# A change to a kernel

A Trainium2 kernel in raw Bass. Each change is traced through the code before it is run; then its result is given, and at the end why.

## The inputs

From the reference program:

~~~python
D_MODEL = 1024
BATCH = 1
SEQ = 256
DEPTH = 1
GRID_W = 64
CTX_LEN = 256
N_BRANCH = 3
BRANCH_WIDTH = D_MODEL // 2
POOL_WINDOWS = (2, 4, 8, 16)
POOL_GROUPS = len(POOL_WINDOWS)
POOL_GROUP_DIM = BRANCH_WIDTH // POOL_GROUPS
DIFF_HEAD_DIM = 64
DIFF_HEADS = BRANCH_WIDTH // (2 * DIFF_HEAD_DIM)
DIFF_V_DIM = 2 * DIFF_HEAD_DIM
DIFF_QK_WIDTH = DIFF_HEADS * 2 * DIFF_HEAD_DIM
DIFF_V_WIDTH = DIFF_HEADS * DIFF_V_DIM
ROPE_AXIS_FREQS = DIFF_HEAD_DIM // 4
ROPE_THETA = 10000.0
Q_BLOCK = 128
RWKV_HEAD = 64
RWKV_HEADS = BRANCH_WIDTH // RWKV_HEAD
RWKV_WIDTH = RWKV_HEADS * RWKV_HEAD
DECAY_LORA = 64
AAA_LORA = 64
GATE_LORA = 128
RWKV_SPLITS = (RWKV_WIDTH, RWKV_WIDTH, RWKV_WIDTH, 2 * DECAY_LORA, 2 * AAA_LORA, GATE_LORA)
RWKV_IN = 3 * RWKV_WIDTH + 2 * DECAY_LORA + 2 * AAA_LORA + GATE_LORA
IN_SPLITS = (BRANCH_WIDTH, DIFF_QK_WIDTH, DIFF_QK_WIDTH, DIFF_V_WIDTH, RWKV_IN, N_BRANCH * D_MODEL)
N_GROUPS = 4
EXPERTS_PER_GROUP = 8
TOP_K = 2
N_MOD = 6
def setup_inputs(seed=0):
    out = dict(first_inputs(seed))
    for name, value in second_inputs(seed + 1).items():
        if name != "x":
            out[name + "_2"] = value
    return out
def setup_inputs(seed=0):
    import zlib
    import numpy as np
    out = dict(_drawn_inputs(seed))
    spreads = {}
    factors = {'norm1_g': 2.801,
     'pool_scale': 2.903,
     'q_norm_g': 6.383,
     'k_norm_g': 5.819,
     'lambda_qk': 8.0,
     'subln_g': 4.424,
     'decay_w2': 4.473,
     'aaa_a2': 3.102,
     'k_k': 3.183,
     'gn_w': 6.814,
     'gn_b': 7.977,
     'mla_q_norm_2': 8.0,
     'mla_kv_norm_2': 8.0,
     'na_rel_bias_2': 28.394,
     'swa_sinks_2': 56.404}
    for name, (base, spread) in spreads.items():
        noise = np.random.default_rng([zlib.crc32(name.encode()), seed]).standard_normal(out[name].shape)
        drawn = base * np.exp(spread * noise) if base else spread * noise
        out[name] = jnp.asarray(drawn.astype(out[name].dtype))
    for name, factor in factors.items():
        out[name] = (out[name] * factor).astype(out[name].dtype)
    return out
~~~

## The kernel

This version passes the check below. Parts that the changes do not touch are left out, as marked.

~~~python
import math
from contextlib import ExitStack
import numpy as np
import concourse.bass as bass
from concourse import mybir
F32 = mybir.dt.float32
U32 = mybir.dt.uint32
I32 = mybir.dt.int32
ALU = mybir.AluOpType
ACT = mybir.ActivationFunctionType
AX = mybir.AxisListType.X
P = 128
D = 1024
KD = D // P
SEQ = 256
CTX = 256
T = CTX + SEQ
LAT = slice(CTX, T)
# ... lines 19 to 23 left out
CH = 64
NCH = T // CH
NE, NG, EPG = 32, 4, 8
SLOTS = 64
# ... lines 28 to 35 left out
TILE = 2048
UPT = TILE // P
RING = 6
# ... lines 39 to 59 left out
def constants():
    eye = np.eye(P, dtype=np.float32)
    i, j = np.arange(P)[:, None], np.arange(P)[None, :]
    c = {}
    c["ident"] = eye
    c["ones"] = np.ones((P, P), np.float32)
    c["blk"] = (i // 64 == j // 64).astype(np.float32)
    c["cos64"], c["sin64"], c["perm64"] = _rope(32, 64)
    c["cos32"], c["sin32"], c["perm32"] = _rope(16, 32)
# ... lines 69 to 81 stand in the diff
    q, k = np.arange(SEQ)[:, None], np.arange(SEQ)[None, :]
    far = np.where(np.abs(q - k) <= 128, 0.0, NEG).astype(np.float32)
    c["swa"] = np.concatenate([far[:P], far[P:]], 1)
    c["number"] = np.arange(P, dtype=np.float32)[:, None]
    cnt = []
    for w in POOL_WINDOWS:
        lo = np.clip(np.arange(SEQ) - w // 2, 0, SEQ - 1)
        hi = np.clip(np.arange(SEQ) + w // 2 - 1, 0, SEQ - 1)
# ... lines 90 to 92 left out
def offsets(widths):
    out, at = {}, 0
# ... lines 95 to 99 left out
CONST_WIDTHS = [(n, v.shape[1]) for n, v in constants().items() if n not in LATE]
CONST_AT, CONST_W = offsets(CONST_WIDTHS)
# ... lines 102 to 110 left out
SW_W = max(SW1_W, SW2_W)
# ... lines 112 to 127 left out
class Side:
    def __init__(self, nc, eng, name, full, back, chain, reads, named):
        self.nc, self.eng, self.name = nc, eng, name
        self.full, self.back, self.chain = full, back, chain
        self.reads, self.named = reads, named
        self.n_back = self.n_chain = self.n_read = 0
        self.own = {}
        self.base, self.it, self.step = {}, None, {}
    def at(self, key, value):
        if self.it is None or key not in self.step:
            return value
        return value + self.it * self.step[key]
    def take(self):
        bank, n = self.reads[self.n_read]
        self.n_read += 1
        self.eng.wait_ge(self.full, self.at("full", n))
        return bank
    def gives(self, ins):
        ins.then_inc(self.back, 1)
        self.n_back += 1
        self.eng.wait_ge(self.back, self.at("back_" + self.name, self.n_back))
    def given(self, ins):
        ins.then_inc(self.back, 1)
        self.n_back += 1
    def does(self, ins):
        ins.then_inc(self.chain, 1)
        self.n_chain += 1
        self.eng.wait_ge(self.chain, self.at("chain_" + self.name, self.n_chain))
    def signals(self, ins, name):
        sem = self.named(name)
        ins.then_inc(sem, 1)
        self.own[name] = self.own.get(name, 0) + 1
        self.eng.wait_ge(sem, self.at(name, self.own[name]))
def build(nc, dram, out):
    with ExitStack() as ctx:
        def sb(name, cols, dt=F32):
            return ctx.enter_context(nc.sbuf_tensor(name, [P, cols], dt))
        sems = {}
        def S(name):
            if name not in sems:
                sems[name] = ctx.enter_context(nc.semaphore(name))
            return sems[name]
        ring = sb("ring", RING * TILE)
# ... lines 171 to 173 left out
        con = sb("con", CONST_W)
        sw = sb("sw", SW_W)
# ... lines 176 to 187 left out
        MX, LM, GNC = 148, 80, 96
        neglam = small[:, LM + 4:LM + 5]
# ... lines 190 to 196 stand in the diff
            o, w = CONST_AT[name]
            return con[:, o:o + w]
# ... lines 199 to 201 left out
        def region(base, cols, pattern=None, **kw):
            v = arena[:, base:base + cols]
            return v.rearrange(pattern, **kw) if pattern else v
        slots_x = [ring[:, i * TILE:(i + 1) * TILE] if i < RING else region(EXTRA + (i - RING) * TILE, TILE)
                   for i in range(BODY)]
        id2 = C("eye64")
# ... lines 208 to 210 left out
        full, chain = S("product_complete"), {n: S(f"{n}_step") for n in ("act", "dve")}
        back = {n: S(f"{n}_gave_back") for n in ("act", "dve")}
        ring_full = [S(f"weights_in_{i}") for i in range(RING)]
        full_x, back_x = S("expert_product_complete"), {n: S(f"{n}_gave_back_expert") for n in ("act", "dve")}
        ring_x = [S(f"expert_weights_in_{i}") for i in range(BODY)]
        ORDER = ("act", "dve", "dve", "dve", "dve", "dve", "act", "act", "act", "dve", "dve", "act")
# ... lines 217 to 222 left out
        reads = {"act": [], "dve": []}
        tile_free = []
# ... lines 225 to 239 left out
        LW = region(0, 4096, "p (x t) -> p x t", x=8)
        AG = region(4096, 4096, "p (x t) -> p x t", x=8)
        ARL = region(8192, 4096, "p (x c n) -> p x c n", x=8, c=4)
        ARC = region(12288, 2048, "p (x c n) -> p x c n", x=8, c=4)
        u_r = region(14336, 1024, "p (j t) -> p j t", j=4)
        u_k = region(15360, 2048, "p (j t) -> p j t", j=4)
        u_v = region(17408, 2048, "p (j t) -> p j t", j=4)
        u_w, u_a, u_g = region(19456, 512), region(19968, 512), region(20480, 256)
        KK = region(20736, 2048, "p (j t) -> p j t", j=4)
        TMP = 22784
# ... lines 250 to 267 stand in the diff
        ysq = region(9216, 1024, "p (x n) -> p x n", x=16)
        sig = region(0, 6 * 256, "p (x t) -> p x t", x=6)
# ... lines 270 to 315 left out
        dstd = region(ATT + 5120, 1024, "p (h t) -> p h t", h=4)
        RKs = region(19456, 1024, "p (j t) -> p j t", j=4)
# ... lines 318 to 326 stand in the diff
            return dict(p=at(1024 * (u % 3)), t=at(3072 + 1024 * (u % 2)),
                        nm=small[:, MX + 8 * (u % 4):MX + 8 * (u % 4) + 2],
# ... lines 329 to 331 left out
        def pair(u, base, qk, nk, pv, to, bias=None, sink=None, comb=False, need=()):
            return dict(work(u, base), qk=qk, nk=nk, pv=pv, out=to, bias=bias, sink=sink, comb=comb, need=need)
        HALF = (slice(0, 64), slice(64, 128))
# ... lines 335 to 370 left out
        def barrier(side, name, k):
            me = side if isinstance(side, str) else side.name
            eng = {"pe": nc.tensor, "act": nc.scalar, "dve": nc.vector}[me]
            if me != "pe":
                if side.n_back:
                    eng.wait_ge(side.back, side.n_back)
# ... lines 377 to 379 left out
            for other in ("pe", "act", "dve"):
                if other != me:
# ... lines 382 to 390 stand in the diff
                    return v
# ... lines 392 to 401 stand in the diff
                b, reader = j
# ... lines 403 to 410 stand in the diff
                        pe.wait_ge(st["back"][w], at("back_" + w, gave[w]))
            def unit(n=1):
                u = st["unit"]
                t, o = divmod(u, UPT)
                assert o + n <= UPT
                if o == 0:
                    pe.wait_ge(st["ring"][t % len(st["ring"])], at("tile", 16 * (t // len(st["ring"]) + 1)))
# ... lines 418 to 424 left out
            def mm(o, l, r, start, stop, **kw):
                return nc.tensor.matmul(o, l, r, start=start, stop=stop, **kw)
            def phase(k):
                if st["n"]:
                    pe.wait_ge(full, st["n"])
# ... lines 430 to 436 left out
            def modulation(x, of, cond, flush=True):
# ... lines 438 to 449 left out
                if k < KD - 1:
                    last.then_inc(full, 1)
# ... lines 452 to 489 left out
            def attention(name, pairs):
                n = len(pairs)
                turned = {}
                scored[name] = []
                for u in range(n + 3):
                    if u < n:
                        it = pairs[u]
                        for sem, count in it["need"]:
                            pe.wait_ge(S(sem), count)
# ... lines 499 to 589 left out
            for x in range(8):
# ... lines 591 to 600 left out
                src = q_in[:, x, :] if x < 4 else k_in[:, x - 4, LAT]
# ... lines 602 to 642 left out
            def quad(o, l, r, start=True, stop=True):
                for hh in range(2):
                    h = slice(64 * hh, 64 * hh + 64)
                    last = mm(o[h], l[h], r[h], start, stop)
# ... lines 647 to 774 stand in the diff
            for half in range(2):
                j = job("dve")
                b = banks[j[0]][:, :].rearrange("p (j c n) -> p j c n", j=2, c=4)
                for j2 in range(2):
                    for c in range(4):
                        last = quad(b[:, j2, c, :], ysum[:, c, 2 * half + j2, :], id2)
# ... lines 781 to 825 left out
            pe.wait_ge(S("counted"), 1)
# ... lines 827 to 864 left out
            marks["gathered"] = dict(gave)
            drained()
            n_rounds = rounds(pe)
            outer = (dict(st), dict(gave))
# ... lines 869 to 875 stand in the diff
                    j = job(reader)
                    for t in range(tiles):
                        ws = [[unit(4) for _ in range(4)] for x in range(2)]
                        for k in range(4):
                            for x in range(2):
                                c = (4 * t + k) * PAIR + SLOTS * x
                                last = mm(banks[j[0]][SLOTS * x:SLOTS * (x + 1), :], src[:, c:c + SLOTS], ws[x][k],
                                          t + k == 0, 4 * t + k == 4 * tiles - 1)
                        if t < tiles - 1:
                            last.then_inc(st["full"], 1)
# ... lines 886 to 890 left out
                pe.wait_ge(st["back"]["dve"], at("back_dve", marks["expert"]["dve"]))
                scatter(0)
                two_experts("dve", hte, 2)
                product = gave["dve"]
                scatter(1)
                pe.wait_ge(st["back"]["dve"], at("back_dve", product))
# ... lines 897 to 900 left out
                turned = gave["act"]
                pe.wait_ge(S("selected"), it + 2)
                gather(0)
                pe.wait_ge(st["back"]["act"], at("back_act", turned))
# ... lines 905 to 910 left out
                gather(1)
            assert st["n"] == 2 * PER["n"] and len(free_x) == BODY
# ... lines 913 to 919 stand in the diff
            scatter(1)
            drained("dve")
# ... lines 922 to 963 left out
            for who in up:
                pe.wait_ge(back[who], up[who])
# ... lines 966 to 992 left out
            for x in range(9):
                src = okk[:, LAT] if x == 8 else oq[:, x, :]
# ... lines 995 to 1015 left out
        def _(act):
# ... lines 1017 to 1020 left out
            act.dma_start(con[:, 0:2 * P], dram["con"][:, 0:2 * P]).then_inc(S("params_in"), 16)
            act.dma_start(arena[:, ATT:ATT + 4096], dram["xin"]).then_inc(S("x_in"), 16)
            act.dma_start(con[:, 2 * P:CONST_W], dram["con"][:, 2 * P:CONST_W]).then_inc(S("tables_in"), 16)
            act.wait_ge(S("params_in"), 32)
            def norm(name, sq, cols, after=None, lead=0):
                n = cols.stop - cols.start
                for k in range(KD):
                    if after:
                        act.wait_ge(back["dve"], marks[after]["dve"] + k + 1)
# ... lines 1030 to 1032 left out
            def modulate(name, cols, shift):
                for k in range(KD):
                    if name != "n1":
                        act.wait_ge(S("scaled_" + name), k + 1)
                    for x in ((0, 1) if cols.start == 0 else (0,)):
# ... lines 1038 to 1040 left out
                        ins = f(A[:, k, seg], A[:, k, seg], ACT.Identity, bias=bias, scale=sc)
# ... lines 1042 to 1079 left out
            act.wait_ge(back["act"], a.n_back)
            norm("n1", sq_t, slice(0, T))
            act.dma_start(sw[:, 0:SW1_W], dram["sw1"]).then_inc(S("small_in"), 16)
# ... lines 1083 to 1093 left out
            for x in range(8):
                n = SEQ if x < 4 else T
                src = q_in[:, x, :] if x < 4 else k_in[:, x - 4, :]
                if x >= 2:
                    act.wait_ge(S("qk_normed"), x - 1)
                act.wait_ge(back["act"], a.n_back)
# ... lines 1100 to 1130 left out
            for x in range(8):
                act.wait_ge(S("cumulated"), x + 1)
                f(dch[:, x, :], tots[:, x, :], ACT.Exp, scale=LOG_DECAY)
                f(e1, cumt, ACT.Exp, scale=LOG_DECAY)
                f(e2, e4, ACT.Exp, scale=LOG_DECAY)
                a.signals(f(e3, cumt, ACT.Exp, scale=-LOG_DECAY), "exps")
                if x in (2, 5, 7):
# ... lines 1138 to 1162 stand in the diff
            barrier(a, "", 3)
            for i in range(3 * KD):
# ... lines 1165 to 1167 left out
                a.given(f(sig[:, i % 6, :], b[:, 0:SEQ], ACT.Sigmoid))
            norm("n2", sq_m, LAT, after="res_n2")
# ... lines 1170 to 1204 left out
            act.dma_start(sw[:, 0:SW2_W], dram["sw2"]).then_inc(S("small_in"), 16)
            act.dma_start(arena[:, 20480:22528], dram["xin2"]).then_inc(S("x2_in"), 16)
            copies(KD, lambda k: H[:, k, 0:CTX])
            act.wait_ge(back["act"], a.n_back)
# ... lines 1209 to 1215 left out
            for x in range(3):
                src = pq[:, x, :] if x < 2 else ckv
# ... lines 1218 to 1236 left out
            def ffn(n, name):
                for g in range(FT):
                    if g >= 2:
                        act.wait_ge(back["dve"], marks[name]["dve"] + g - 1)
# ... lines 1241 to 1260 left out
            act.wait_ge(back["act"], a.n_back)
# ... lines 1262 to 1264 left out
        def _(dve):
# ... lines 1266 to 1268 left out
            ADD, SUB, MUL, MAX, EQ = ALU.add, ALU.subtract, ALU.mult, ALU.max, ALU.is_equal
# ... lines 1270 to 1390 left out
            def unit_keys(jt):
                dve.wait_ge(back["act"], marks["keys_rooted"][jt])
# ... lines 1393 to 1396 left out
            def shift(m):
                b = v.take()
                if m < 4:
                    dst, src = u_r[:, m, :], b[:, 0:SEQ]
                elif m == RW_G:
                    dst, src = u_g, b[:, LAT]
                else:
                    dst = (u_k[:, m - 4, :] if m < 8 else u_v[:, m - 8, :] if m < 12 else u_w if m == RW_W else u_a)
                    src = b[:, :]
# ... lines 1406 to 1412 left out
            for x in range(8):
                n = SEQ if x < 4 else T
                src = q_in[:, x, :] if x < 4 else k_in[:, x - 4, :]
                lat = q_in[:, x, :] if x < 4 else k_in[:, x - 4, LAT]
                r = rs2[:, x % 2, 0:n]
                dve.wait_ge(back["act"], marks["qk_rooted"][x])
# ... lines 1419 to 1435 left out
            for h in range(4):
                dve.wait_ge(back["act"], marks["diffnorm"]["act"] + h + 1)
# ... lines 1438 to 1444 left out
            dve.wait_ge(back["act"], marks["lora"]["act"] + 16)
# ... lines 1446 to 1452 left out
            for x in range(8):
# ... lines 1454 to 1458 left out
                if d == 0:
                    ins = tt(e4, cumt, lw, SUB)
                else:
                    v.does(tt(l3, tots[:, x, :].unsqueeze(2).broadcast_to((P, NCH, CH)), c3, SUB))
                    ins = tt(cumt, e4, lw, ADD)
# ... lines 1464 to 1482 left out
            def modulate_later():
                x = next(later)
                if x <= ADA:
                    modulation(x, mod2a, Q("mod_b0", 0, 96))
                else:
                    modulation(x - ADA, mod2b, Q("mod_b1", 0, 96))
            for step in range(NCH):
# ... lines 1490 to 1533 stand in the diff
            b16 = lambda z: z.unsqueeze(2).broadcast_to((P, 16, 64))
            v.does(V.tensor_reduce(mean, y16, AX, ADD))
# ... lines 1536 to 1542 left out
            for half in range(2):
                b = v.take()[:, :].rearrange("p (j t) -> p j t", j=2)
                for x in range(2):
                    jt = 2 * half + x
                    ins = ts(rwo[:, jt, :], b[:, x, :], Q("gn_w", jt), Q("gn_b", jt), MUL, ADD)
# ... lines 1548 to 1554 left out
            for m in range(KD):
                for n in range(3):
                    i = 3 * m + n
                    b = v.take()
                    dve.wait_ge(back["act"], marks["merge"]["act"] + i + 1)
                    s_ = sig[:, i % 6, :]
                    v.gives(tt(s_, s_, b[:, 0:SEQ], MUL))
                    if n == 0:
                        ins = V.tensor_copy(merged[:, m, :], s_)
                    else:
                        ins = tt(merged[:, m, :], merged[:, m, :], s_, ADD)
                    v.signals(ins, "branch_mixed")
            def residual(m, part, cols, x=None):
# ... lines 1568 to 1580 left out
                dve.wait_ge(back["dve"], v.n_back)
# ... lines 1582 to 1587 left out
            for i in range(2):
# ... lines 1589 to 1614 left out
                o1, o2 = r8[:, 112:144], r8[:, 144:176]
# ... lines 1616 to 1828 left out
    two = lambda a, b: np.stack([col(a), col(b)], 2).reshape(P, -1)
# ... lines 1830 to 1860 left out
    con = constants()
# ... lines 1862 to 1876 left out
~~~

## The check

Each version is built for the chip and then run in the instruction-level simulator with its race detector on. The run must end, and the outputs must be finite and agree with the reference within bounds. A version can fail by a data race, a semaphore race, a deadlock, NaN or inf, wrong values, a read of memory that it has not written, or a refusal by the build. The simulator fills memory that was never written with NaN and refuses most reads of bytes that still belong to an earlier tile.

## Change 1, to the kernel above

~~~diff
--- before.py
+++ after.py
@@ -69,13 +69,13 @@
     c["restart"] = np.tile((np.arange(T) % CH != 0).astype(np.float32), (P, 1))
     a, b = (np.arange(P) % 64)[:, None], np.arange(64)[None, :]
     bd = (a // 32 == b // 32)
-    for d in range(2):
-        before = a < b if d == 0 else a > b
-        upto = a <= b if d == 0 else a >= b
-        after = a > b if d == 0 else a < b
-        c[f"mB{d}"] = np.concatenate([before & bd, upto], 1).astype(np.float32)
-        c[f"mK{d}"] = np.concatenate([before, upto], 1).astype(np.float32)
-        c[f"mA{d}"] = np.concatenate([after & bd, after & ~bd], 1).astype(np.float32)
+    order = [(a < b, a <= b, a > b), (a > b, a >= b, a < b)]
+    for d, (early, upto, late) in enumerate(order):
+        c[f"mB{d}"] = np.concatenate([early & bd, upto], 1).astype(np.float32)
+    for d, (early, upto, late) in enumerate(order):
+        c[f"mK{d}"] = np.concatenate([early, upto], 1).astype(np.float32)
+    for d, (early, upto, late) in enumerate(order):
+        c[f"mA{d}"] = np.concatenate([late & bd, late & ~bd], 1).astype(np.float32)
     c["eye64"] = (a == b).astype(np.float32)
     c["tri"] = (i < j).astype(np.float32)
     c["iota"] = np.tile(np.arange(SLOTS, dtype=np.float32), (P, 1))
@@ -190,7 +190,9 @@
         c0t = small[:, 128:143]
         oneka = small[:, 144:148]
         negsink = small[:, 64:80]
-        banks = [ctx.enter_context(nc.psum_tensor(f"bank{i}", [P, 512], F32)) for i in range(8)]
+        psum = ctx.enter_context(nc.psum_tensor("bank", [P, 8 * 512], F32))
+        banks = [psum[:, 512 * i:512 * (i + 1)] for i in range(8)]
+        twin = [psum[:, 1024 * i:1024 * (i + 1)].rearrange("p (d n) -> p d n", d=2) for i in range(3)]
         H = Ht[:, :].rearrange("p (k t) -> p k t", k=KD)
         A = At[:, :].rearrange("p (k t) -> p k t", k=KD)
         def C(name):
@@ -250,18 +252,19 @@
         cumt, e1, e2, e3, e4 = (region(TMP + 512 * i, 512) for i in range(5))
         dch = small[:, 0:64].rearrange("p (x c) -> p x c", x=8)
         g_out = A[:, 0:4, 0:CTX]
-        SC = {}
-        for d, spans in enumerate((((15360, 2048), (19456, 1280)), ((20736, 2048), (22784, 2560)))):
-            o, o2 = spans[0][0], spans[1][0]
-            SC[d] = dict(
-                BM=region(o, 512, "p (j n) -> p j n", j=4), KM=region(o + 512, 512, "p (j n) -> p j n", j=4),
-                MA=region(o + 1024, 512, "p (j n) -> p j n", j=4),
-                Ad=region(o + 1536, 256, "p (j n) -> p j n", j=4), Ao=region(o + 1792, 256, "p (j n) -> p j n", j=4),
-                bt=region(o2, 256, "p (j n) -> p j n", j=4), kt=region(o2 + 256, 256, "p (j n) -> p j n", j=4),
-                vt=region(o2 + 512, 256, "p (j n) -> p j n", j=4), Pt=region(o2 + 768, 256, "p (j n) -> p j n", j=4),
-                X=region(o2 + 1024, 256, "p (j n) -> p j n", j=4))
-            SC[d]["Uu"] = SC[d]["MA"][:, :, 0:64]
-            SC[d]["state"] = sw[:, 1024 + 256 * d:1280 + 256 * d].rearrange("p (j n) -> p j n", j=4)
+        def of_jt(base, n):
+            return region(base, 8 * n, "p (d j n) -> p d j n", d=2, j=4)
+        SC = 19456
+        BM, KM, MA = of_jt(SC, 128), of_jt(SC + 1024, 128), of_jt(SC + 2048, 128)
+        Ad, Ao = of_jt(SC + 3072, 64), of_jt(SC + 3584, 64)
+        bt, kt, vt = (of_jt(SC + 4096 + 512 * i, 64) for i in range(3))
+        bkv = region(SC + 4096, 1536, "p (w d m) -> p d w m", w=3, d=2)
+        Pt, X = of_jt(15360, 64), of_jt(15872, 64)
+        Uu = MA[:, :, :, 0:64]
+        state = [sw[:, 1024:1536].rearrange("p (d j n) -> p d j n", d=2, j=4), of_jt(16384, 64)]
+        def both(name):
+            o, w = CONST_AT[name + "0"]
+            return con[:, o:o + 2 * w].rearrange("p (d n) -> p d n", d=2)
         ysum = sw[:, 0:1024].rearrange("p (c j n) -> p c j n", c=4, j=4)
         rk_t = u_r
         rwo = region(8192, 1024, "p (j t) -> p j t", j=4)
@@ -318,9 +321,6 @@
         bon = region(10240, 256)
         rtmp = region(ATT2, 256)
         cnt_c, swa_c = region(16640, 1024), region(5120, 512)
-        def ktvt(d):
-            o = 19456 if d == 0 else 22784
-            return region(o + 256, 512)
         marks = {}
         def work(u, base):
             at = lambda o: [region(base + o + 512 * i, 512) for i in range(2)]
@@ -382,9 +382,9 @@
                     eng.wait_ge(S(f"{other}_at_phase"), k)
         @block.tensor
         def _(pe):
-            st = {"n": 0, "rr": 0, "unit": 0, "loop": None, "banks": 8, "full": full, "back": back, "ring": ring_full, "free": tile_free}
+            st = {"n": 0, "rr": 0, "unit": 0, "loop": None, "banks": 8, "twin": 0, "single": None, "full": full, "back": back, "ring": ring_full, "free": tile_free}
             gave = {"act": 0, "dve": 0}
-            last_user = [None] * 8
+            last_user = [[] for _ in range(8)]
             tpos = {"base": 0}
             def at(key, v):
                 if st["loop"] is None:
@@ -392,10 +392,9 @@
                 it, step = st["loop"]
                 return v + it * step[key]
             def job(reader, own=False):
-                b = 7 if own else st["rr"] % st["banks"]
+                b = 7 if own else st["rr"] % st["banks"] if st["single"] is None else st["single"]
                 st["rr"] += not own
-                if last_user[b] is not None:
-                    who, n = last_user[b]
+                for who, n in last_user[b]:
                     pe.wait_ge(st["back"][who], at("back_" + who, n))
                 return b, reader
             def done(j, last):
@@ -403,8 +402,23 @@
                 last.then_inc(st["full"], 1)
                 st["n"] += 1
                 gave[reader] += 1
-                last_user[b] = (reader, gave[reader])
+                last_user[b] = [(reader, gave[reader])]
                 reads[reader].append((banks[b], st["n"]))
+            def twin_job(*readers):
+                i = st["twin"] % 3
+                st["twin"] += 1
+                for who, n in last_user[2 * i]:
+                    pe.wait_ge(back[who], n)
+                return i, readers
+            def twin_done(j, last):
+                i, readers = j
+                last.then_inc(full, 1)
+                st["n"] += 1
+                for who in readers:
+                    gave[who] += 1
+                    reads[who].append((twin[i], st["n"]))
+                last_user[2 * i] = last_user[2 * i + 1] = [(who, gave[who]) for who in readers]
+                return dict(gave)
             def drained(*who):
                 for w in who or ("act", "dve"):
                     if gave[w]:
@@ -647,128 +661,151 @@
                 return last
             later = iter(range(ADA, 2 * ADA + 1))
             modulate_later = lambda: modulation(next(later), 2 * ADA, cond2)
+            def four(o, l, r, flip=True, start=True, stop=True):
+                for d in range(2):
+                    for hh in range(2):
+                        to = hh ^ 1 if d and flip else hh
+                        last = mm(o[d][HALF[to]], l[d][HALF[hh]], r[d][HALF[hh]], start, stop)
+                return last
+            def counted(last):
+                last.then_inc(full, 1)
+                st["n"] += 1
+                return st["n"]
+            def ready(counts, *who):
+                for w in who:
+                    pe.wait_ge(back[w], counts[w])
+            GROUPS = ((0, 1), (2, 3))
+            st["single"] = 6
+            for b in range(6):
+                for who, n in last_user[b]:
+                    pe.wait_ge(back[who], n)
+                last_user[b] = []
+            of = lambda z, *at: [z[(slice(None), d) + at] for d in range(2)]
+            eyes = [id2, id2]
             for step in range(NCH):
                 lat = step >= NCH // 2
                 cs = [step, (3 - step) if not lat else (NCH - 1 - (step - 4))]
                 two = 128 if lat else 64
-                def ar(d, jt, c):
-                    x = 4 * d + jt
-                    return ARL[:, x, c - 4, :] if lat else ARC[:, x, c, :]
-                tk = lambda c: slice(c * CH, (c + 1) * CH)
-                ready = {}
-                marks["step", step] = dict(gave)
-                for d in range(2):
-                    c = cs[d]
-                    for src in (AG, LW):
-                        j = job("dve")
-                        b = banks[j[0]][:, :].rearrange("p (j n) -> p j n", j=4)
-                        for jt in range(4):
-                            last = quad(b[:, jt, 0:two], src[:, 4 * d + jt, tk(c)], ar(d, jt, c))
-                        done(j, last)
-                    j = job("dve")
-                    b = banks[j[0]][:, :].rearrange("p (x j n) -> p x j n", x=2, j=4)
-                    for jt in range(4):
-                        quad(b[:, 0, jt, :], ar(d, jt, c)[:, 0:64], AG[:, 4 * d + jt, tk(c)])
-                        last = quad(b[:, 1, jt, :], AG[:, 4 * d + jt, tk(c)], id2)
-                    done(j, last)
-                    j = job("act")
-                    b = banks[j[0]][:, :].rearrange("p (x j n) -> p x j n", x=2, j=4)
-                    for jt in range(4):
-                        quad(b[:, 0, jt, :], LW[:, 4 * d + jt, tk(c)], id2)
-                        last = quad(b[:, 1, jt, :], u_v[:, jt, tk(c)], id2)
-                    done(j, last)
-                    ready[d] = dict(gave)
+                tk = [slice(c * CH, (c + 1) * CH) for c in cs]
+                of_x = lambda z, jt: [z[:, 4 * d + jt, tk[d]] for d in range(2)]
+                def ar(jt, lo, hi):
+                    return [(ARL[:, 4 * d + jt, cs[d] - 4, lo:hi] if lat else ARC[:, 4 * d + jt, cs[d], lo:hi])
+                            for d in range(2)]
+                made = {}
+                for g, jts in enumerate(GROUPS):
+                    j = twin_job("dve")
+                    b = twin[j[0]]
+                    for i, jt in enumerate(jts):
+                        four(of(b, slice(i * P, i * P + two)), of_x(AG, jt), ar(jt, 0, two))
+                        last = four(of(b, slice(256 + i * P, 256 + i * P + two)), of_x(LW, jt), ar(jt, 0, two))
+                    twin_done(j, last)
+                    j = twin_job("dve", "act")
+                    b = twin[j[0]]
+                    for i, jt in enumerate(jts):
+                        part = lambda w: of(b, slice(w * P + i * 64, w * P + i * 64 + 64))
+                        four(part(0), ar(jt, 0, 64), of_x(AG, jt))
+                        four(part(1), of_x(AG, jt), eyes)
+                        four(part(2), of_x(LW, jt), eyes)
+                        last = four(part(3), [u_v[:, jt, tk[d]] for d in range(2)], eyes)
+                    made[g] = twin_done(j, last)
+                    marks["turned", step, g] = made[g]["dve"]
                 for level in range(5):
-                    for d in range(2):
-                        w = SC[d]
-                        for who in ready[d]:
-                            pe.wait_ge(back[who], ready[d][who])
+                    for g, jts in enumerate(GROUPS):
+                        if level == 0:
+                            pe.wait_ge(S("masked"), 2 * step + g + 1)
+                        else:
+                            ready(made[g], "act", "dve")
+                        if level == 1:
+                            pe.wait_ge(S("begun"), 2 * step + g + 1)
                         if level > 0:
-                            j = job("dve")
-                            b = banks[j[0]][:, 0:256].rearrange("p (j n) -> p j n", j=4)
-                            for jt in range(4):
-                                last = quad(b[:, jt, :], w["MA"][:, jt, 64:128], w["Pt"][:, jt, :])
-                            done(j, last)
+                            j = twin_job("dve")
+                            b = twin[j[0]]
+                            for i, jt in enumerate(jts):
+                                o = of(b, slice(i * 64, i * 64 + 64))
+                                four(o, of(MA, jt, slice(64, 128)), of(Pt, jt), stop=False)
+                                last = four(o, eyes, of(Pt, jt), start=False)
+                            made[g] = twin_done(j, last)
                         if level < 4:
-                            j = job("act")
-                            b = banks[j[0]][:, :].rearrange("p (j n) -> p j n", j=4)
-                            for jt in range(4):
-                                mk = w["BM"][:, jt, 0:64] if level == 0 else w["MA"][:, jt, 0:64]
-                                ak = w["Ad"][:, jt, :] if level == 0 else w["MA"][:, jt, 64:128]
+                            j = twin_job("act")
+                            b = twin[j[0]]
+                            for i, jt in enumerate(jts):
+                                mk = of(BM, jt, slice(0, 64)) if level == 0 else of(MA, jt, slice(0, 64))
+                                ak = of(Ad, jt) if level == 0 else of(MA, jt, slice(64, 128))
                                 if level < 3:
-                                    quad(b[:, jt, 0:64], ak, mk)
-                                last = quad(b[:, jt, 64:128], mk, ak)
-                            done(j, last)
-                        ready[d] = dict(gave)
+                                    four(of(b, slice(i * P, i * P + 64)), ak, mk, flip=level > 0)
+                                last = four(of(b, slice(i * P + 64, i * P + P)), mk, ak, flip=level > 0)
+                            made[g] = twin_done(j, last)
                     if level % 2:
                         modulate_later()
-                for d in range(2):
-                    w = SC[d]
-                    pe.wait_ge(back["dve"], ready[d]["dve"])
-                    j = job("act")
-                    b = banks[j[0]][:, :].rearrange("p (j n) -> p j n", j=4)
-                    for jt in range(4):
-                        quad(b[:, jt, 0:64], w["Ao"][:, jt, :], w["Pt"][:, jt, :])
-                        last = quad(b[:, jt, 64:128], w["Pt"][:, jt, :], id2)
-                    done(j, last)
-                    ready[d] = dict(gave)
-                for d in range(2):
-                    w = SC[d]
-                    pe.wait_ge(back["act"], ready[d]["act"])
-                    j = job("dve")
-                    b = banks[j[0]][:, 0:256].rearrange("p (j n) -> p j n", j=4)
-                    for jt in range(4):
-                        last = quad(b[:, jt, :], w["MA"][:, jt, 64:128], w["MA"][:, jt, 0:64])
-                    done(j, last)
-                    ready[d] = dict(gave)
+                for g, jts in enumerate(GROUPS):
+                    ready(made[g], "dve")
+                    j = twin_job("act")
+                    b = twin[j[0]]
+                    for i, jt in enumerate(jts):
+                        four(of(b, slice(i * P, i * P + 64)), of(Ao, jt), of(Pt, jt))
+                        last = four(of(b, slice(i * P + 64, i * P + P)), of(Pt, jt), eyes)
+                    made[g] = twin_done(j, last)
+                for g, jts in enumerate(GROUPS):
+                    ready(made[g], "act")
+                    j = twin_job("dve")
+                    b = twin[j[0]]
+                    for i, jt in enumerate(jts):
+                        last = four(of(b, slice(i * 64, i * 64 + 64)), of(MA, jt, slice(64, 128)), of(MA, jt, slice(0, 64)))
+                    made[g] = twin_done(j, last)
                 modulate_later()
-                ready_x, ready_u = {}, {}
-                for d in range(2):
-                    w, c = SC[d], cs[d]
-                    if step:
-                        pe.wait_ge(S("state_ready"), 2 * (step - 1) + d + 1)
-                    j = job("act")
-                    b = banks[j[0]][:, 0:256].rearrange("p (j n) -> p j n", j=4)
-                    for jt in range(4):
-                        for hh in range(2):
-                            h = slice(64 * hh, 64 * hh + 64)
-                            if step:
-                                mm(b[h, jt, :], ar(d, jt, c)[h, 0:64], w["state"][h, jt, :], True, False)
-                            last = mm(b[h, jt, :], w["KM"][h, jt, 0:64], w["vt"][h, jt, :], not step, True)
-                    done(j, last)
-                    ready_x[d] = gave["act"]
-                for d in range(2):
-                    w = SC[d]
-                    pe.wait_ge(back["act"], ready_x[d])
-                    pe.wait_ge(back["dve"], ready[d]["dve"])
-                    j = job("act")
-                    b = banks[j[0]][:, 0:256].rearrange("p (j n) -> p j n", j=4)
-                    for jt in range(4):
-                        last = quad(b[:, jt, :], w["Pt"][:, jt, :], w["X"][:, jt, :])
-                    done(j, last)
-                    ready_u[d] = gave["act"]
-                for d in range(2):
-                    w, c = SC[d], cs[d]
-                    pe.wait_ge(back["act"], ready_u[d])
-                    if lat:
-                        j = job("dve")
-                        b = banks[j[0]][:, 0:256].rearrange("p (j n) -> p j n", j=4)
-                        for jt in range(4):
-                            for hh in range(2):
-                                h = slice(64 * hh, 64 * hh + 64)
-                                mm(b[h, jt, :], ar(d, jt, c)[h, 64:128], w["state"][h, jt, :], True, False)
-                                mm(b[h, jt, :], w["BM"][h, jt, 64:128], w["Uu"][h, jt, :], False, False)
-                                last = mm(b[h, jt, :], w["KM"][h, jt, 64:128], w["vt"][h, jt, :], False, True)
-                        done(j, last)
-                    if step < NCH - 1:
-                        j = job("dve")
-                        b = banks[j[0]][:, 0:256].rearrange("p (j n) -> p j n", j=4)
-                        for jt in range(4):
-                            for hh in range(2):
-                                h = slice(64 * hh, 64 * hh + 64)
-                                mm(b[h, jt, :], w["bt"][h, jt, :], w["Uu"][h, jt, :], True, False)
-                                last = mm(b[h, jt, :], w["kt"][h, jt, :], w["vt"][h, jt, :], False, True)
-                        done(j, last)
+                entered = {g: twin_job("act") for g in range(2)}
+                for i in range(2):
+                    put = {}
+                    for g, jts in enumerate(GROUPS):
+                        o = of(twin[entered[g][0]], slice(i * 64, i * 64 + 64))
+                        last = four(o, of(KM, jts[i], slice(0, 64)), of(vt, jts[i]), flip=False, stop=not step)
+                        if step:
+                            put[g] = counted(last)
+                        elif i:
+                            entered[g] = twin_done(entered[g], last)
+                    for g, jts in enumerate(GROUPS) if step else ():
+                        o = of(twin[entered[g][0]], slice(i * 64, i * 64 + 64))
+                        pe.wait_ge(S("state_ready"), 2 * (step - 1) + g + 1)
+                        pe.wait_ge(full, put[g])
+                        last = four(o, ar(jts[i], 0, 64), of(state[step % 2], jts[i]), start=False)
+                        if i:
+                            entered[g] = twin_done(entered[g], last)
+                for g, jts in enumerate(GROUPS):
+                    ready(entered[g], "act")
+                    ready(made[g], "dve")
+                    j = twin_job("act")
+                    b = twin[j[0]]
+                    for i, jt in enumerate(jts):
+                        last = four(of(b, slice(i * 64, i * 64 + 64)), of(Pt, jt), of(X, jt), flip=False)
+                    made[g] = twin_done(j, last)
+                if step < NCH - 1:
+                    for g, jts in enumerate(GROUPS):
+                        ready(made[g], "act")
+                        j = twin_job("dve")
+                        b = twin[j[0]]
+                        for i, jt in enumerate(jts):
+                            o = of(b, slice(i * 64, i * 64 + 64))
+                            four(o, of(bt, jt), of(Uu, jt), stop=False)
+                            last = four(o, of(kt, jt), of(vt, jt), start=False)
+                        twin_done(j, last)
+                if lat:
+                    for g in range(2):
+                        ready(made[g], "act")
+                    j = {g: twin_job("dve") for g in range(2)}
+                    for i in range(2):
+                        put = {}
+                        for g, jts in enumerate(GROUPS):
+                            o = of(twin[j[g][0]], slice(i * 64, i * 64 + 64))
+                            put[g] = counted(four(o, ar(jts[i], 64, 128), of(state[step % 2], jts[i]), flip=False,
+                                                  stop=False))
+                        for g, jts in enumerate(GROUPS):
+                            o = of(twin[j[g][0]], slice(i * 64, i * 64 + 64))
+                            pe.wait_ge(full, put[g])
+                            four(o, of(BM, jts[i], slice(64, 128)), of(Uu, jts[i]), start=False, stop=False)
+                            last = four(o, of(KM, jts[i], slice(64, 128)), of(vt, jts[i]), start=False)
+                            if i:
+                                twin_done(j[g], last)
+            st["single"] = None
             modulate_later()
             st["banks"] = 8
             pe.wait_ge(S("y_normed"), 1)
@@ -869,7 +906,7 @@
             st.update(n=PER["n"], unit=0, rr=0, full=full_x, back=back_x, ring=ring_x, free=free_x)
             gave.update(act=PER["act"], dve=PER["dve"])
             for x, who in enumerate(ORDER):
-                last_user[x % 8] = (who, ORDER[:x + 1].count(who))
+                last_user[x % 8] = [(who, ORDER[:x + 1].count(who))]
             with nc.tensor.Fori(0, n_rounds) as it:
                 st["loop"] = (it, {"back_act": PER["act"], "back_dve": PER["dve"], "tile": 16})
                 def two_experts(reader, src, tiles):
@@ -913,7 +950,7 @@
             assert all(gave[w] == 2 * PER[w] for w in gave)
             st.update(outer[0])
             gave.update(outer[1])
-            last_user[:] = [None] * 8
+            last_user[:] = [[] for _ in range(8)]
             for who in ("act", "dve"):
                 pe.wait_ge(back_x[who], n_rounds * PER[who] + PER[who])
             scatter(0)
@@ -1138,25 +1175,34 @@
                     modulation(KD - 1)
             barrier(a, "", 2)
             later = iter(range(ADA, 2 * ADA))
+            pairs_of = lambda z, g: z[:, :, 2 * g:2 * g + 2, :]
+            flat = lambda z, g: pairs_of(z, g).rearrange("p d j n -> p d (j n)")
             for step in range(NCH):
-                for d in range(2):
+                for g in range(2):
                     b = a.take()
-                    a.given(f(ktvt(d), b[:, :], ACT.Copy))
+                    act.wait_ge(back["dve"], marks["turned", step, g])
+                    a.given(f(bkv[:, :, :, g * P:(g + 1) * P], b[:, :, P:512].rearrange("p d (w m) -> p d w m", w=3),
+                              ACT.Copy))
                 for level in range(4):
-                    for d in range(2):
-                        b = a.take()[:, :].rearrange("p (j n) -> p j n", j=4)
-                        lo = 0 if level < 3 else 64
-                        a.given(f(SC[d]["MA"][:, :, lo:128], b[:, :, lo:128], ACT.Copy))
+                    for g in range(2):
+                        b = a.take()
+                        if level < 3:
+                            a.given(f(flat(MA, g), b[:, :, 0:256], ACT.Copy))
+                        else:
+                            a.given(f(pairs_of(MA, g)[:, :, :, 64:128],
+                                      b[:, :, 0:256].rearrange("p d (j n) -> p d j n", j=2)[:, :, :, 64:128], ACT.Copy))
                     if level % 2:
                         modulation(next(later))
-                for d in range(2):
-                    b = a.take()[:, :].rearrange("p (j n) -> p j n", j=4)
-                    a.given(f(SC[d]["MA"], b, ACT.Copy))
+                for g in range(2):
+                    b = a.take()
+                    a.given(f(flat(MA, g), b[:, :, 0:256], ACT.Copy))
                 modulation(next(later))
-                for key in ("X", "Uu"):
-                    for d in range(2):
-                        b = a.take()[:, 0:256].rearrange("p (j n) -> p j n", j=4)
-                        a.given(f(SC[d][key], b, ACT.Copy))
+                for g in range(2):
+                    b = a.take()
+                    a.given(f(flat(X, g), b[:, :, 0:P], ACT.Copy))
+                for g in range(2):
+                    b = a.take()
+                    a.given(f(pairs_of(Uu, g), b[:, :, 0:P].rearrange("p d (j n) -> p d j n", j=2), ACT.Copy))
             act.wait_ge(S("y_var"), 1)
             a.signals(f(small[:, GNC:GNC + 16], small[:, GNC:GNC + 16], ACT.Sqrt, bias=eps_c[:, 1:2], scale=1.0 / 64),
                       "y_std")
@@ -1490,44 +1536,49 @@
                 lat = step >= NCH // 2
                 cs = [step, (3 - step) if not lat else (NCH - 1 - (step - 4))]
                 two = 128 if lat else 64
-                bc = lambda mk: mk.unsqueeze(1).broadcast_to((P, 4, mk.shape[1]))
-                j4 = lambda b, n=512: b[:, 0:n].rearrange("p (j n) -> p j n", j=4)
-                for d in range(2):
-                    w = SC[d]
+                of_two = lambda b, lo, n: b[:, :, lo:lo + 2 * n].rearrange("p d (j n) -> p d j n", j=2)
+                bc = lambda mk: mk.unsqueeze(2).broadcast_to((P, 2, 2, mk.shape[2]))
+                eye = C("eye64").unsqueeze(1).unsqueeze(1).broadcast_to((P, 2, 2, 64))
+                pick = lambda z, g: z[:, :, 2 * g:2 * g + 2, :]
+                for g in range(2):
                     b = v.take()
-                    v.gives(tt(w["BM"][:, :, 0:two], j4(b)[:, :, 0:two], bc(C(f"mB{d}")[:, 0:two]), MUL))
-                    tt(w["Pt"], w["BM"][:, :, 0:64], bc(C("eye64")), ADD)
+                    mB, mK, mA = both("mB"), both("mK"), both("mA")
+                    v.does(tt(pick(BM, g)[:, :, :, 0:two], of_two(b, 0, 128)[:, :, :, 0:two], bc(mB[:, :, 0:two]), MUL))
+                    v.given(tt(pick(KM, g)[:, :, :, 0:two], of_two(b, 256, 128)[:, :, :, 0:two],
+                               bc(mK[:, :, 0:two]), MUL))
                     b = v.take()
-                    v.given(tt(w["KM"][:, :, 0:two], j4(b)[:, :, 0:two], bc(C(f"mK{d}")[:, 0:two]), MUL))
-                    b = v.take()
-                    tt(w["Ad"], j4(b, 256), bc(C(f"mA{d}")[:, 0:64]), MUL)
-                    tt(w["Ao"], j4(b, 256), bc(C(f"mA{d}")[:, 64:128]), MUL)
-                    v.given(V.tensor_copy(w["bt"], b[:, 256:512].rearrange("p (j n) -> p j n", j=4)))
-                dve.wait_ge(back["dve"], v.n_back)
-                for level in range(1, 6):
-                    for d in range(2):
+                    tt(pick(Ad, g), of_two(b, 0, 64), bc(mA[:, :, 0:64]), MUL).then_inc(S("masked"), 1)
+                    v.given(tt(pick(Ao, g), of_two(b, 0, 64), bc(mA[:, :, 64:128]), MUL))
+                    tt(pick(Pt, g), pick(BM, g)[:, :, :, 0:64], eye, ADD).then_inc(S("begun"), 1)
+                for level in range(5):
+                    for g in range(2) if level else ():
                         b = v.take()
-                        v.gives(tt(SC[d]["Pt"], SC[d]["Pt"], j4(b, 256), ADD))
+                        v.given(V.tensor_copy(pick(Pt, g), of_two(b, 0, 64)))
                     if level % 2:
                         modulate_later()
-                for d in range(2):
-                    w, c = SC[d], cs[d]
-                    if lat:
+                for g in range(2):
+                    b = v.take()
+                    v.given(tt(pick(Pt, g), pick(Pt, g), of_two(b, 0, 64), ADD))
+                modulate_later()
+                if step < NCH - 1:
+                    for g in range(2):
                         b = v.take()
-                        y = ysum[:, c - 4, :, :]
-                        if step < 6:
-                            v.gives(V.tensor_copy(y, j4(b, 256)))
+                        old, new = pick(state[step % 2], g), pick(state[(step + 1) % 2], g)
+                        if step:
+                            v.gives(tt(new, old, of_two(b, 0, 64), ADD))
                         else:
-                            v.gives(tt(y, y, j4(b, 256), ADD))
-                    if step < NCH - 1:
-                        b = v.take()
-                        dd = dch[:, 4 * d:4 * d + 4, c].unsqueeze(2).broadcast_to((P, 4, 64))
-                        if step:
-                            v.gives(tt(w["state"], w["state"], j4(b, 256), ADD))
-                            v.signals(tt(w["state"], w["state"], dd, MUL), "state_ready")
-                        else:
-                            v.gives(V.tensor_copy(w["state"], j4(b, 256)))
-                            v.signals(tt(w["state"], w["state"], dd, MUL), "state_ready")
+                            v.gives(V.tensor_copy(new, of_two(b, 0, 64)))
+                        for d in range(2):
+                            dd = dch[:, 4 * d + 2 * g:4 * d + 2 * g + 2, cs[d]].unsqueeze(2).broadcast_to((P, 2, 64))
+                            ins = tt(new[:, d], new[:, d], dd, MUL)
+                        ins.then_inc(S("state_ready"), 1)
+                if lat:
+                    for g in range(2):
+                        b = of_two(v.take(), 0, 64)
+                        for d in range(2):
+                            y = ysum[:, cs[d] - 4, 2 * g:2 * g + 2, :]
+                            ins = V.tensor_copy(y, b[:, d]) if step < 6 else tt(y, y, b[:, d], ADD)
+                        v.given(ins)
             modulate_later()
             y16 = sw[:, 0:1024].rearrange("p (x n) -> p x n", x=16)
             mean, var = small[:, GNC + 16:GNC + 32], small[:, GNC:GNC + 16]
~~~

### Trace

1. Hunks in order.
- Constants: masks emitted as mB0, mB1, mK0, mK1, mA0, mA1.
- PSUM: one tensor of 8*512 fp32; `banks` are slices, `twin[i]` covers banks 2i and 2i+1.
- SBUF: the `SC` dict becomes BM, KM, MA, Ad, Ao, bt, kt, vt, `bkv`, Pt, X, Uu, two states and `both`; `ktvt` goes.
- PE helpers: `single`, `twin_job`, `twin_done`; `last_user` holds lists.
- PE scan: grouped by jt pair, with `four`, `counted`, `ready` and semaphores `masked`, `begun`.
- Expert loop: list form of `last_user`.
- ACT scan: a wait on `marks["turned", step, g]`, wider copies.
- DVE scan: merged masks, Pt copies, state into the other buffer, y last.

2. Masks. `both("mB")` takes o to o+256 and views it as (d, 128). Insertion order makes mB1 follow mB0, and likewise mK and mA. For d=0 the tuple is (a<b, a<=b, a>b) and for d=1 (a>b, a>=b, a<b), equal to the old branches. Values agree.

3. SBUF map. BM 19456-20480, KM to 21504, MA to 22528, Ad to 23040, Ao to 23552, bt/kt/vt to 25088. Pt 15360-15872, X to 16384, state[1] to 16896. `u_v` at 17408-19456 stays clear. The old dict's regions covered 15360-17408 and 19456-24064; the columns up to 25088 that are new to the scan lie in `e2`, `e3` and `e4`. `bkv` has w stride 512, d stride 256, m 256; kt (w=1) begins at 23552+512, as `of_jt` places it. Parts 1, 2, 3 of the product are AG, LW and u_v turned, matching bt, kt, vt.

4. Do the half swaps of `four` cancel? Call U unswapped and S swapped for d=1. First products flip U inputs: BM, KM, Ad, Ao, bt, kt, vt are S. Level 0 has `flip=level > 0` false: MA is S. Pt starts from BM: S. Level 1 gives MA U, Pt U; level 2 S, S; level 3 U, U; level 4 flips Pt to S. Ao (S) with Pt (S) flips to U for both parts of MA; the next product flips to S and is added to Pt, S. KM·vt without flip is S; ar (U) with state flipped is S if state is U. Uu from Pt and X unflipped is S. bt·Uu and kt·vt flipped give a U state, matching `dch`. y: ar·state unflipped is U, BM·Uu and KM·vt flipped are U. Every sum meets in one arrangement.

5. Row tiles sharing a bank and quadrant. Inside one `four`, d=0 sends row half 0 to half 0 and 1 to 1; d=1 swaps both, so each quadrant of a bank has one row tile. A mixed bank occurs in the entering product: KM unflipped then ar flipped. `pe.wait_ge(full, put[g])` stands between them. For y the same wait stands between ar and BM. What of the reverse direction, i=0 flipped then i=1 unflipped in g0's bank? Between them lie g1's four matmuls, which reuse the same four array tiles. The ar matmul of g0 on tile (row 0, column half 1) is followed by g1's on that same tile, and only then, matmuls starting in program order, by g0's KM on (row 1, column half 1). For y in g1, row half 0/column half 0 runs three other products before its write to bank 1. The Trainium skill's page on TensorE says matmuls start and complete in program order; by that spacing the streams do not coincide. This is spacing, not a semaphore, and remains a small risk.

6. Accumulation bits. `start` clears a bank by quadrant. In Pt's job, i=0 runs MA·Pt start, eyes·Pt add, then i=1 starts; i=0 is finished by then. Entering: KM i=0 start, ar add, then i=1. y: ar, BM, KM, then i=1. State job likewise. No open sum loses its bits.

7. Take order, step 0. PE for DVE: g0 two, g1 two; levels 1-4 two each with modulations after 1 and 3; two for the correction; modulation; two states. DVE takes the same. For ACT: one per g, levels 0-3 two each with modulations after 1 and 3, two Ao, modulation, two X, two Uu; ACT matches. Step 4 adds y after state on both sides; step 7 has y alone.

8. Twin slots, step 0: g0 uses 0, 1; g1 uses 2, 0; level 0 uses 1, 2. The level 0 job in twin 1 waits for dve and act counts in `last_user[2 * i]`. The shared job is read by both engines: ACT waits for `marks["turned", step, g]`, which is `gave["dve"]` after that job, incremented by DVE on Ao, its last read of the bank. Thus no two readers meet. The prologue waits on the users of banks 0-5, and `single` 6 keeps ordinary jobs off the twins.

9. Data before PE reads. Level 0 reads BM and Ad: `v.does` completes BM, and Ad carries `masked`, wait 2*step+g+1 (1, 2 at step 0; 15, 16 at step 7). Pt has `begun` with equal counts at level 1. KM and `bkv` are covered by `ready(made[g], "act", "dve")` at level 1. Ao is covered too. State: one increment per g, wait 2*(step-1)+g+1; the d=0 scaling precedes the signalled d=1 one on a strict FIFO. `state[step % 2]` is read by y while DVE writes the other buffer, so reordering y after state is safe.

10. Full count: `counted` adds one to both the semaphore and st["n"]; later entries in `reads` use the raised n. At step 0 no `counted` is called in the entering product. No wait exceeds its supply and no cycle shows.

11. PSUM coverage. At steps 0-3 only 64 of each 128 columns are written in the first job and only `0:two` is read. At level 3 only 64:128 is written and ACT copies just that. Operands have at most three free dimensions, and each DVE tensor_tensor has at most one PSUM input.

12. y: steps 4 and 5 copy chunks {4,7} and {5,6}; 6 and 7 add to them. Bank reuse in the next step makes PE wait on those DVE counts before DVE's next y take. Last trip: `v.given(ins)` replaces `v.gives`, then `modulate_later()`, then the reduction over `y16` reads `ysum`. Is that read ordered? Any `gives` inside DVE's modulation would wait for the full count. That body is left out, so nothing is rested on it; it is a weak spot.

13. A modulation job now lands on bank 6, or on bank 7 if it is an `own` one. One job at a time waits for its last reader; whether it opens two together stands in left-out lines.

14. Weighing: no printed line yields a definite fault. The riskiest new access is the flipped state product into a bank just written by the other row tile, closed by `pe.wait_ge(full, put[g])`. Residual risks are the final y read and the hidden modulation, both pointing to a race. The forecast is a pass.

Verdict before the run: it passes the check (chance of passing: 75 in 100).

### Result

The version failed with a data race.

~~~text
PsumBankConflict: PSUM bank conflict (core 0): PE WRITE(bank) and the earlier PE WRITE(bank) both use PSUM bank 1, partitions 0-31, and nothing orders them: the earlier instruction is PE instruction #1516 and engine PE is only synchronized with PE instructions through #1512. PSUM collision: two Tensor Engine matmuls from different row tiles (stationary operands at SBUF partitions 64 and 0, tiling mode 64x64) write the same PSUM bank quadrant (partitions 0-63 and 0-63) without ordering. The PE array runs different row tiles of one tiling mode concurrently; on trn2 this is NRT error 1004 (PSUM_COLLISION) at 4 or more fp32 columns per matmul and silently wrong sums at 1-2 columns.
Prior Instruction I-1965 :  PE Matmult out=[dt.float32@bank_set+512:[[4096, 64], [1, 64]]] in=[dt.float32@arena_set+1638656:[[25344, 64], [1, 64]], dt.float32@arena_set+1635456:[[25344, 64], [1, 64]]] start_tensor_calc=False stop_tensor_calc=True tile_size=(64, 64) tile_position=(64, 0) 
Current Instruction I-1974 :  PE Matmult out=[dt.float32@bank_set+576:[[4096, 64], [1, 64]]] in=[dt.float32@arena_set+24896:[[25344, 64], [1, 64]], dt.float32@arena_set+21120:[[25344, 64], [1, 64]]] start_tensor_calc=True stop_tensor_calc=False tile_size=(64, 64) tile_position=(0, 0) 
~~~

## Trying a fix

Step 5 found it and trusted spacing. At step 1, #1516 (I-1965) is g0's ar-state product for i=0 on tile (64, 0); I-1974 is KM·vt for i=1 on tile (0, 0). Both write bank 1; PE is synchronized only through #1512. The y loop needs the same wait.

~~~diff
--- before.py
+++ after.py
@@ -755,7 +755,9 @@
                 modulate_later()
                 entered = {g: twin_job("act") for g in range(2)}
+                put = {}
                 for i in range(2):
-                    put = {}
                     for g, jts in enumerate(GROUPS):
+                        if i and step:
+                            pe.wait_ge(full, put[g])
                         o = of(twin[entered[g][0]], slice(i * 64, i * 64 + 64))
                         last = four(o, of(KM, jts[i], slice(0, 64)), of(vt, jts[i]), flip=False, stop=not step)
@@ -771,4 +773,6 @@
                         if i:
                             entered[g] = twin_done(entered[g], last)
+                        else:
+                            put[g] = counted(last)
                 for g, jts in enumerate(GROUPS):
                     ready(entered[g], "act")
@@ -793,7 +797,9 @@
                         ready(made[g], "act")
                     j = {g: twin_job("dve") for g in range(2)}
+                    put = {}
                     for i in range(2):
-                        put = {}
                         for g, jts in enumerate(GROUPS):
+                            if i:
+                                pe.wait_ge(full, put[g])
                             o = of(twin[j[g][0]], slice(i * 64, i * 64 + 64))
                             put[g] = counted(four(o, ar(jts[i], 64, 128), of(state[step % 2], jts[i]), flip=False,
@@ -806,4 +812,6 @@
                             if i:
                                 twin_done(j[g], last)
+                            else:
+                                put[g] = counted(last)
             st["single"] = None
             modulate_later()
~~~

Each group's i=1 product now waits for the completion of its own i=0 sum, in the entering loop and in the y loop. `counted` raises `full` and `st["n"]` together, so later entries in `reads` stay in step, and step 0 is untouched. No matmul carries two increments. The remaining risk is a fault hidden behind this one, chiefly the final read of `ysum` after `v.given(ins)`. Chance of passing: 84 in 100.

The patched version failed with a data race.

~~~text
RaceCondition: Single-core race (core 0)
READ(sw) without proper synchronization with prior op WRITE(sw) which is DVE instruction #575, but this READ is only synchronized with DVE instructions through #573.
Prior Instruction I-12550 : DVE TensorTensor out=[dt.float32@sw_set+128:[[2560, 128], [1, 128]]] in=[dt.float32@sw_set+128:[[2560, 128], [1, 128]], dt.float32@bank_set+2560:[[4096, 128], [1, 128]]] op=AluOpType.add  update:S[dve_gave_back]++1
Current Instruction I-12553 : DVE TensorReduce out=[dt.float32@small_set+112:[[180, 128], [1, 16]]] in=[dt.float32@sw_set:[[2560, 128], [64, 16], [1, 64]]] op=AluOpType.add axis=AxisListType.X  update:S[dve_step]++1
~~~

### A second try, on top of the first

The first try's cause held: the bank conflict no longer shows, and a fault it hid does. DVE #575 (I-12550) adds from bank offset 2560, bank 5, into `sw` at 128. That is step 7's y for g=1, d=1: chunk 4, `jt` 2 and 3. I-12553 is `V.tensor_reduce(mean, y16, AX, ADD)` over `sw` from 0, synchronized only through #573. The change replaced `v.gives`, which waits, by `v.given(ins)`, which only increments, and put y last; step 12 named this weak spot. `modulate_later()` supplies no wait that covers #575. The reduction needs a wait for the complete `dve_gave_back` count. One wait in front of it serves both groups, while `v.gives` would wait at every y. Earlier y sums are separated by the next step's `v.does`.

~~~diff
--- before.py
+++ after.py
@@ -1592,4 +1592,5 @@
             mean, var = small[:, GNC + 16:GNC + 32], small[:, GNC:GNC + 16]
             b16 = lambda z: z.unsqueeze(2).broadcast_to((P, 16, 64))
+            dve.wait_ge(back["dve"], v.n_back)
             v.does(V.tensor_reduce(mean, y16, AX, ADD))
             v.does(ts(mean, mean, 1.0 / 64, None, MUL))
~~~

`v.n_back` at that line counts every increment DVE has issued on its own `back`, #575 included, so the reduction starts after the last y sum has landed. Those increments come from instructions already issued, so the wait cannot deadlock, and no count changes. The scan itself ran up to this read without another report. What remains is the code after the scan, where arena regions are reused, and the values, which no run has yet compared. Chance of passing: 88 in 100.

The patched version passed the check.

The last run confirms both sets of waits: neither the bank conflict nor the `sw` race returns, and the values agree. The patched version was not run on a chip. It cures both faults and keeps the change. It orders somewhat more than the rule needs: the waits before i=1 hold d=0 matmuls too, which never flip, and the wait before the reduction also covers any increments that `modulate_later()`, whose modulation body is left out, counts on `dve_gave_back`. The y waits were not tested alone.

## Why change 1 failed

The deciding rule, from the Trainium skill's PSUM page, is that different row tiles of one tiling mode may not write one bank quadrant unsynchronised. Before the change `quad` kept each half in place, so one quadrant met one row tile within a product.

The second rule, in line with its VectorE page, is that for the checker a VectorE read after a write on the same engine needs a semaphore wait or an explicit drain between them. `v.gives` supplied it.

The skill measures error 1004 for unordered row tiles, but whether it would occur here is unclear: six matmuls stand between the pair. Whether the stale read would occur is unclear too.

The trace in hindsight. Step 5 found the exact place and let it go: "This is spacing, not a semaphore, and remains a small risk." It took program order of matmuls as enough. The TensorE page's order of starts and ends stands beside concurrent row tiles starting about 4 ns apart, and the PSUM page leaves their synchronisation to software.

The printed code showed the gap. `put[g]` at i=0 is counted before the state product, and `state_ready` comes from DVE's earlier work. Step 14 then called the put wait the closing line, though it guards only the other direction. Its "no printed line yields a definite fault" is therefore false.

Step 12 rightly named the final y read as a weak spot, since the modulation body is left out. The second run showed that the body gives no sufficient wait. Step 14 listed this risk and still forecast a pass. The patched version puts a wait in front of the reduction.

To carry over. Intervening matmuls and issue order do not replace that wait for the checker. Where a call that increments and waits becomes one that only increments, find the wait that now orders each later read on the same engine.
